# A change to a kernel

A Trainium2 kernel in raw Bass. Each change is traced through the code before it is run; then its result is given, and at the end why.

## The inputs

From the reference program:

~~~python
D_MODEL = 1024
BATCH = 1
SEQ = 1024
DEPTH = 2
RET_HEADS = 4
RET_DK = 128
RET_DV = 256
RET_CHUNK = 128
RET_THETA = 10000.0
DIL_HEADS = 8
DIL_HD = 64
DIL_PAIRS = ((128, 1), (512, 4), (2048, 16))
DIL_BLOCK = 128
ROPE_THETA = 500000.0
ROPE_DIMS = DIL_HD // 4
GDN_HEADS = 8
GDN_DK = 128
GDN_DV = 128
GDN_CHUNK = 64
GDN_CONV = 4
D_FF = 2816
FFN_CONV = 3
DN_ALPHA = (2.0 * DEPTH) ** 0.25
DN_BETA = (8.0 * DEPTH) ** -0.25
EPS = 1e-5
N_EVEN = (DEPTH + 1) // 2
N_ODD = DEPTH // 2
RET_QK_W = RET_HEADS * RET_DK
RET_V_W = RET_HEADS * RET_DV
DIL_W = DIL_HEADS * DIL_HD
EV_IN = 2 * RET_QK_W + 2 * RET_V_W + 3 * DIL_W
EV_MIX = RET_V_W + DIL_W
GDN_W = GDN_HEADS * GDN_DK
OD_IN = 4 * GDN_W + 2 * GDN_HEADS
kernel_name = "hybrid_retention_dilated_gdn_deepnorm"
F32 = jnp.float32
_drawn_inputs = setup_inputs
def setup_inputs(seed: int = 0) -> dict:
    key = jax.random.key(seed)
    ks = jax.random.split(key, 20)
    nrm = lambda kk, shape, scale: jax.random.normal(kk, shape, F32) * scale
    x = nrm(ks[0], (BATCH, SEQ, D_MODEL), 1.0)
    start = jax.random.randint(ks[1], (BATCH, 1), 0, 4096, dtype=jnp.int32)
    positions = start + jnp.arange(SEQ, dtype=jnp.int32)[None, :]
    ev_w_in = nrm(ks[2], (N_EVEN, D_MODEL, EV_IN), D_MODEL ** -0.5)
    ev_w_out = nrm(ks[3], (N_EVEN, EV_MIX, D_MODEL), EV_MIX ** -0.5 * DN_BETA)
    od_w_in = nrm(ks[4], (N_ODD, D_MODEL, OD_IN), D_MODEL ** -0.5)
    od_conv_w = nrm(ks[5], (N_ODD, GDN_CONV, 3 * GDN_W), GDN_CONV ** -0.5)
    od_a_log = jnp.log(jax.random.uniform(ks[6], (N_ODD, GDN_HEADS), F32, 1.0, 16.0))
    dt = jnp.exp(jax.random.uniform(ks[7], (N_ODD, GDN_HEADS), F32, math.log(1e-3), math.log(1e-1)))
    od_dt_bias = dt + jnp.log(-jnp.expm1(-dt))
    od_norm_w = 1.0 + nrm(ks[8], (N_ODD, GDN_DV), 0.02)
    od_w_out = nrm(ks[9], (N_ODD, GDN_W, D_MODEL), GDN_W ** -0.5 * DN_BETA)
    ffn_w_up = nrm(ks[10], (DEPTH, D_MODEL, 2 * D_FF), D_MODEL ** -0.5)
    ffn_conv_w = nrm(ks[11], (DEPTH, FFN_CONV, 2 * D_FF), FFN_CONV ** -0.5)
    ffn_conv_b = nrm(ks[12], (DEPTH, 2 * D_FF), 0.01)
    ffn_w_down = nrm(ks[13], (DEPTH, D_FF, D_MODEL), D_FF ** -0.5 * DN_BETA)
    ln1_g = 1.0 + nrm(ks[14], (DEPTH, D_MODEL), 0.02)
    ln1_b = nrm(ks[15], (DEPTH, D_MODEL), 0.01)
    ln2_g = 1.0 + nrm(ks[16], (DEPTH, D_MODEL), 0.02)
    ln2_b = nrm(ks[17], (DEPTH, D_MODEL), 0.01)
    return {"x": x, "positions": positions, "ev_w_in": ev_w_in, "ev_w_out": ev_w_out,
            "od_w_in": od_w_in, "od_conv_w": od_conv_w, "od_a_log": od_a_log,
            "od_dt_bias": od_dt_bias, "od_norm_w": od_norm_w, "od_w_out": od_w_out,
            "ffn_w_up": ffn_w_up, "ffn_conv_w": ffn_conv_w, "ffn_conv_b": ffn_conv_b,
            "ffn_w_down": ffn_w_down, "ln1_g": ln1_g, "ln1_b": ln1_b,
            "ln2_g": ln2_g, "ln2_b": ln2_b}
def setup_inputs(seed=0):
    import zlib
    import numpy as np
    out = dict(_drawn_inputs(seed))
    spreads = {}
    factors = {'od_norm_w': 24.525, 'ffn_conv_b': 8.0, 'ln1_b': 3.571, 'ln2_b': 3.768}
    for name, (base, spread) in spreads.items():
        noise = np.random.default_rng([zlib.crc32(name.encode()), seed]).standard_normal(out[name].shape)
        drawn = base * np.exp(spread * noise) if base else spread * noise
        out[name] = __import__('jax').numpy.asarray(drawn.astype(out[name].dtype))
    for name, factor in factors.items():
        out[name] = (out[name] * factor).astype(out[name].dtype)
    return out
~~~

## The kernel

This version passes the check below. Parts that the changes do not touch are left out, as marked.

~~~python
from contextlib import ExitStack
import numpy as np
import concourse.bass as bass
import concourse.mybir as mybir
from concourse.alu_op_type import AluOpType as ALU
P = 128
SEQ = 1024
D = 1024
TT = SEQ // P
KD = D // P
NB = 512
HALF_T = TT // 2
HALF = SEQ // 2
# ... lines 14 to 42 left out
    def sem(self, name):
        self.sems.append(self.nc.alloc_semaphore(name=f"{self.prefix}_{name}"))
        return self.sems[-1]
# ... lines 46 to 54 left out
class Beside:
    def __init__(self, **steps):
        self.steps = steps
    def run(self, name, eng):
        if name in self.steps:
            self.steps[name](eng)
class Ahead:
    def __init__(self, sc, name, place, cuts, sources, n_in):
        self.place, self.sources = place, sources
        self.w_in = [sc.sem(f"{name}_w_in{s}") for s in range(n_in)]
# ... lines 65 to 68 left out
    def load(self, sp):
        width = 2 * D // len(self.sources)
        for i, source in enumerate(self.sources):
            sp.dma_start(self.place[2][:, i * width:(i + 1) * width], source).then_inc(self.w_in[i], 16)
    def split_hi(self, act):
        hi, lo, raw = self.place
        for sem in self.w_in[:len(self.sources)]:
# ... lines 76 to 98 left out
class OpeningWeights:
    def __init__(self, top, name, place, w):
        self.hi, self.lo, self.raw = (part.rearrange("p (k n) -> p k n", n=HALF) for part in place)
        self.w = w
        self.w_in = [top.sem(f"{name}_w_open{s}") for s in range(2)]
        self.w_hi_done, self.w_lo_done = top.sem(f"{name}_w_hi_done"), top.sem(f"{name}_w_lo_done")
    def load(self, sp):
        for s in range(2):
            sp.dma_start(self.raw[:, 2 * s:2 * s + 2], self.w[:, 2 * s:2 * s + 2, 0:HALF]).then_inc(self.w_in[s], 16)
    def split_hi(self, act):
        for s in range(2):
            act.wait_ge(self.w_in[s], 16)
            act.copy(self.hi[:, 2 * s:2 * s + 2], self.raw[:, 2 * s:2 * s + 2]).then_inc(self.w_hi_done, 1)
    def split_lo(self, dve):
        for s in range(2):
            cut = slice(2 * s, 2 * s + 2)
            dve.wait_ge(self.w_hi_done, s + 1)
            dve.tensor_tensor(self.lo[:, cut], self.raw[:, cut], f32(self.hi[:, cut]), ALU.subtract).then_inc(self.w_lo_done, 1)
# ... lines 117 to 133 left out
class Late:
# ... lines 135 to 184 left out
    def wait_hi_copied(self, eng):
        eng.wait_ge(self.hi_copied, TT - self.FIRST)
    def wait_copied(self, eng):
        eng.wait_ge(self.raw_copied, TT - self.FIRST)
# ... lines 189 to 193 left out
    def wait_stored(self, eng):
        eng.wait_ge(self.stored, 32)
# ... lines 196 to 271 left out
def project_tokens(nc, name, xhi, xlo, w, n_tiles, out, x_dram=None, beside=None, func=ACT.Copy,
                   stored=None, first=None, places=None):
    with ExitStack() as ctx:
        sc = Scope(nc, ctx, name)
# ... lines 276 to 284 left out
        w_in = first.w_in if first else [sc.sem(f"w_in{s}") for s in range(2)]
# ... lines 286 to 292 left out
        KH = KD // 2
# ... lines 294 to 305 left out
        def _(sp):
            def load_w(n, s):
                sp.wait_ge(lo_ready, KD * n + KH * (s + 1))
                sp.dma_start(w_raw[:, s * KH:(s + 1) * KH, :],
                             w[ds(n, 1), :, s * KH:(s + 1) * KH, :].rearrange("a p k n -> p (a k) n")
                             ).then_inc(w_in[s], 16)
# ... lines 312 to 328 left out
        def _(act):
# ... lines 330 to 335 left out
            def split_hi(n, with_x=False, done=0):
                for k in range(done, KD):
                    if k % KH == 0:
                        act.wait_ge(w_in[k // KH], 16 * n + 16)
# ... lines 340 to 427 left out
def project_pairs(nc, name, xhi, xlo, w, n_tiles, out, x_dram, beside, stored, chunk, factor, cos, sin, ident):
    KH = KD // 2
# ... lines 430 to 432 left out
    with ExitStack() as ctx:
        sc = Scope(nc, ctx, name)
# ... lines 435 to 443 left out
        w_in = [sc.sem(f"w_in{b}") for b in range(4)]
# ... lines 445 to 477 left out
        def _(sp):
            def load_w(n, s, place, b):
                sp.dma_start(place, w[n, :, s * KH:(s + 1) * KH, :]).then_inc(w_in[b], 16)
# ... lines 481 to 584 left out
        def _(act):
# ... lines 586 to 593 left out
            def split_hi(g, i):
# ... lines 595 to 599 left out
                if i < 2:
                    act.wait_ge(w_in[i], 16 * (g + 2))
                elif i == 6:
                    act.wait_ge(w_in[3], 16 * (g + 1))
# ... lines 604 to 622 left out
            for k in range(KD):
                if k % KH == 0:
                    act.wait_ge(w_in[k // KH], 16)
# ... lines 626 to 641 left out
            for g in range(GROUPS):
                for i in range(ORDER):
                    if i < ORDER - 1:
                        split_hi(g, i + 1)
                    elif g + 1 < GROUPS:
# ... lines 647 to 654 left out
        def _(dve):
# ... lines 656 to 677 left out
            def first_sums(g):
                for b in range(2, 4):
                    dve.wait_ge(w_in[b], 16 * (g + 1))
# ... lines 681 to 689 left out
            def add(g, i):
                p = ORDER * g + i
                for t in range(HALF_T):
                    if i == 1:
                        kept, made, side = stage, ORDER * g + 1, 1
                        dve.wait_ge(copied, 4 * HALF_T * g + t + 1)
                    elif i == 4:
                        kept, made, side = stage, ORDER * g + 3, 3
                        dve.wait_ge(copied, 4 * HALF_T * g + 2 * HALF_T + t + 1)
                    else:
                        kept, made, side = u2, ORDER * g + 5, 5
                        dve.wait_ge(copied, 4 * HALF_T * g + HALF_T + t + 1)
                    dve.wait_ge(prod_done, HALF_T * made + t + 1)
                    dve.tensor_tensor(kept[:, t], kept[:, t], banks(g, side)[:, t], ALU.add).then_inc(added, 1)
# ... lines 704 to 720 left out
            for g in range(GROUPS):
                for i in range(ORDER):
                    if i < ORDER - 1:
                        split_lo(g, i + 1)
                    elif g + 1 < GROUPS:
# ... lines 726 to 748 left out
def ffn_up(nc, kept, xhi, xlo, x_raw, w_raw, w, taps_dram, h_dram, h_stored, first, places, following, rows, ident, late=None):
    KH = KD // 2
# ... lines 751 to 753 left out
    with ExitStack() as ctx:
        sc = Scope(nc, ctx, kept.prefix + "_tiles")
        c, conv, h = (x_raw[:, 2 * n:2 * n + 2] for n in range(3))
        sums = x_raw[:, 6:8].rearrange("p a (k n) -> p (a k) n", n=P).rearrange("p (i k) n -> p i k n", k=KH)
        taps = kept.sbuf("taps", [P, KF, 2, FFN_CONV + 1])
        kept.sbuf("align", [P, 16])
# ... lines 760 to 765 left out
        first_in, first_hi, first_lo = first.w_in[0], first.hi_ready, first.lo_ready
# ... lines 767 to 777 left out
        c11_done, c12_done, c21_done, c22_done = (kept.sem(f"c{e}_done") for e in (11, 12, 21, 22))
        tap_done = kept.sem("tap_done")
        tap_added = kept.sem("tap_added")
        gate_done = kept.sem("gate_done")
        up_done = kept.sem("up_done")
        h_done = kept.sem("h_done")
# ... lines 784 to 810 left out
        def last_tap(act, j, g):
            if j < PLAIN:
                act.wait_ge(evicted, 2 * j + g + 1)
            elif g == 0:
# ... lines 815 to 1165 left out
def project_out(nc, name, a, k_tiles, w, resid, gain, bias, ident, out, hi=None, place=None,
                first=None, following=None, rows=None, a_stored=None, lead=None, raw=None, spread=False, more=None):
    with ExitStack() as ctx:
        sc = Scope(nc, ctx, name)
# ... lines 1170 to 1196 left out
        w_in = first.w_in if first else [sc.sem(f"w_in{s}") for s in range(2)]
# ... lines 1198 to 1234 left out
        def raws(e):
# ... lines 1236 to 1242 left out
            return a_from, w_raw[:, e // 2], a_landed, w_in[e // 2], 16 * (2 * KP - ENDING // 2 + 1)
# ... lines 1244 to 1248 left out
        def wait_finished(eng, t):
            if beside(t):
                eng.wait_ge(finished[1], besides.index(t) + 1)
            else:
                eng.wait_ge(finished[0], in_turn(t))
# ... lines 1254 to 1257 left out
        def _(sp):
# ... lines 1259 to 1261 left out
            def load(step, k, s, hf):
                sp.wait_ge(lo_ready, 2 * step + 2)
                sp.dma_start(w_raw[:, s], w[ds(k, 1)].rearrange("a p n -> (a p) n")).then_inc(w_in[s], 16)
# ... lines 1265 to 1269 left out
            if rows:
                for s in range(2):
                    sp.wait_ge(lo_ready, 7 + s)
                    sp.wait_ge(a_stored[s], 16 * (KP - 1))
# ... lines 1274 to 1283 left out
            if rows:
                for s in range(2):
                    sp.wait_ge(a_stored[s], 16 * KP)
# ... lines 1287 to 1309 left out
        def _(act):
# ... lines 1311 to 1316 left out
            for hf in range(2):
                with act.Fori(1 if first and hf == 0 else 0, KP - hf * ENDING // 2) as i:
                    for s in range(2):
# ... lines 1320 to 1324 left out
                        act.wait_ge(w_in[s], 16 * (hf * KP + i) + 16)
# ... lines 1326 to 1430 left out
        def _(dve):
# ... lines 1432 to 1462 left out
                dve.tensor_scalar(rstd[:, t], mean_var[:, t, 1:2], EPS, None, ALU.add).then_inc(rstd_ready, 1)
            def centre(t):
                dve.wait_ge(moments, t + 1)
                dve.scalar_tensor_tensor(out=y[:, t], in0=y[:, t], scalar=mean_var[:, t, 0:1], in1=gain_b[:],
                                         op0=ALU.subtract, op1=ALU.mult).then_inc(centred, 1)
            def finish(t):
                dve.wait_ge(centred, in_turn(t))
                dve.wait_ge(rstd_done, t + 1)
                dve.scalar_tensor_tensor(out=y[:, t], in0=y[:, t], scalar=rstd[:, t], in1=bias_b[:],
                                         op0=ALU.mult, op1=ALU.add).then_inc(finished[0], 1)
            if lead:
                lead.run("vector", dve)
            if first and not rows:
                for s in range(2):
                    dve.wait_ge(hi_ready, s + 3)
                    dve.tensor_tensor(a_lo[:, s], a_part(s, s, 0), f32(a_hi[:, s]), ALU.subtract).then_inc(lo_ready, 1)
            with dve.Fori(1 if first else 0, KP) as i:
                for s in range(2):
                    split_lo(0, 2 * i + s, s)
            split_lo(1, 0, 0)
            dve.wait_ge(resid_in, 16 * TT)
            dve.wait_ge(affine_in, 32)
            for t in range(HALF_T):
                add_resid(t)
            for k in range(1, PEELED):
                split_lo(1, k, k % 2)
                if k <= 2:
                    tile_moments(2 * k - 2)
                    tile_moments(2 * k - 1)
                elif k <= 2 + HALF_T:
                    centre(k - 3)
                    finish(k - 3)
            if KP - ENDING // 2 > PEELED // 2:
                with dve.Fori(PEELED // 2, KP - ENDING // 2) as i:
                    for s in range(2):
                        split_lo(1, 2 * i + s, s)
            for e in range(ENDING):
                split_lo_ending(e)
            if following:
                following.split_lo(dve)
            if spread or more:
                for t in range(HALF_T, OWN):
                    add_resid(t)
                    tile_moments(t)
                    centre(t)
                    finish(t)
            else:
                add_resid(HALF_T)
                for t in range(HALF_T, TT):
                    if t + 1 < TT:
                        add_resid(t + 1)
                    tile_moments(t)
                for t in range(HALF_T, TT):
                    if not beside(t):
                        centre(t)
                        finish(t)
        @block.gpsimd
        def _(pool):
            pool.wait_ge(power_set, 1)
            for t in range(OWN):
                pool.wait_ge(rstd_ready, t + 1)
                pool.tensor_tensor(rstd[:, t], rstd[:, t], power[:], ALU.pow).then_inc(rstd_done, 1)
                if beside(t):
                    i = besides.index(t)
                    pool.wait_ge(rstd_done, t + 1)
                    pool.tensor_tensor(shift[:, i], mean_var[:, t, 0:1], rstd[:, t], ALU.mult).then_inc(shifted, 1)
                    pool.wait_ge(shifted, i + 1)
                    pool.tensor_scalar(shift[:, i], shift[:, i], -1.0, None, ALU.mult).then_inc(nmr_done, 1)
            pool.wait_ge(affine_in, 32)
            for i, t in enumerate(besides):
                pool.wait_ge(normed, i + 1)
                pool.tensor_tensor(y[:, t], y[:, t], gain_b[:], ALU.mult).then_inc(scaled, 1)
                pool.wait_ge(scaled, i + 1)
                pool.tensor_tensor(y[:, t], y[:, t], bias_b[:], ALU.add).then_inc(finished[1], 1)
        if more:
            return Late(y, gain_b, bias_b, stats, mean_var, rstd, power, ident, out, hi, raw, sums(TT - 1))
def project_blocks(nc, name, w, resid, gain, bias, out, one, first, rows, a_stored, lead, lent):
    KH = KF // 2
    BLOCKS = (KH + 1) // 2
    ORDER = 7
    CHUNKS = ORDER * BLOCKS
    ENDING = 3
    P1, P7, P6, P4, P5, P2, P3 = range(ORDER)
    with ExitStack() as ctx:
        sc = Scope(nc, ctx, name)
        a_kept = sc.sbuf("a_kept", [P, KH, HALF])
        w_kept = sc.sbuf("w_kept", [P, KH, HALF])
        a_raw = sc.sbuf("a_raw", [P, KH, HALF])
        hi_own, lo_own = (sc.sbuf(f"{part}_own", [P, 2 * D], F32R) for part in ("hi", "lo"))
        y = sc.sbuf("y", [P, TT, D])
        stats = sc.sbuf("stats", [P, TT, 2, 6])
        mean_var = sc.sbuf("mean_var", [P, TT, 2])
        rstd = sc.sbuf("rstd", [P, TT, 1])
        power = sc.sbuf("power", [P, 1])
        acc = sc.psum("acc", [P, 2, HALF_T, NB])
        w_ring = lent[:, 0:4].rearrange("p e (k n) -> p e k n", n=HALF)
        gain_b, bias_b = lent[:, 6], lent[:, 7]
        a_kept_in, w_kept_in, a_in = ([sc.sem(f"{part}_in{j}") for j in range(BLOCKS)] for part in ("a_kept", "w_kept", "a"))
        w_in = [sc.sem(f"w_in{e}") for e in range(4)]
        left_in, whole_in, right_in = sc.sem("left_in"), sc.sem("whole_in"), sc.sem("right_in")
        affine_in = sc.sem("affine_in")
        power_set = sc.sem("power_set")
        a_hi_done, a_lo_done, w_hi_done, w_lo_done = rows.a_hi_done, rows.a_lo_done, first.w_hi_done, first.w_lo_done
        a_sum, w_sum = sc.sem("a_sum"), sc.sem("w_sum")
        used = sc.sem("used")
        tile_done = sc.sem("tile_done")
        added = sc.sem("added")
        stats_done, moments = sc.sem("stats_done"), sc.sem("moments")
        rstd_ready, rstd_done = sc.sem("rstd_ready"), sc.sem("rstd_done")
        centred, finished = sc.sem("centred"), sc.sem("finished")
        stored = sc.sem("stored")
        dram = rows.dram
        LEFT, RIGHT = slice(0, NB), slice(NB, 2 * NB)
        FIRST_TOKS, LAST_TOKS = slice(0, HALF), slice(HALF, SEQ)
        def block(c):
            i, s = divmod(c, BLOCKS)
            return (s - 1) % BLOCKS if i == P3 else s
        def size(j):
            return min(2, KH - 2 * j)
        def kept(x, j):
            return x[:, 2 * j:2 * j + size(j)]
        def ring(q, j):
            return w_ring[:, q % 4, 0:size(j)]
        def ring_of(c):
            i, s = divmod(c, BLOCKS)
            return 2 * s + 1 if i == P7 else BLOCKS * (2 + (P4, P5, P2, P3).index(i)) + s
        def slot(c):
            s = c % 4
            if s < 2:
                cut = slice(2 * s, 2 * s + 2)
                return rows.hi[:, cut], rows.lo[:, cut], first.hi[:, cut], first.lo[:, cut]
            hi, lo = (part.rearrange("p (x k n) -> p x k n", x=2, n=HALF) for part in (one[:2] if s == 2 else (hi_own, lo_own)))
            return hi[:, 0], lo[:, 0], hi[:, 1], lo[:, 1]
        def a_source(c):
            i, j = c // BLOCKS, block(c)
            return kept(a_raw if i in (P4, P5, P2) else a_kept, j)
        def w_source(c):
            i, j = c // BLOCKS, block(c)
            return kept(w_kept, j) if i in (P1, P6) else ring(ring_of(c), j)
        def tile(n, t):
            half, cols = ((1, LEFT), (0, RIGHT), (0, LEFT), (0, LEFT), (0, RIGHT), (1, LEFT), (1, RIGHT))[n]
            return y[:, HALF_T * half + t, cols]
        def wait_ring(eng, q):
            eng.wait_ge(w_in[q % 4], 16 * (q // 4 + 1))
        code = ctx.enter_context(nc.Block())
        @code.sync
        def _(sp):
            def load_a_kept(j):
                sp.dma_start(kept(a_kept, j), dram[:, 2 * j:2 * j + size(j), LAST_TOKS]).then_inc(a_kept_in[j], 16)
            def load_w_kept(j):
                sp.dma_start(kept(w_kept, j), w[:, 2 * j:2 * j + size(j), LEFT]).then_inc(w_kept_in[j], 16)
            def load_a(use, j):
                if use == 1:
                    sp.wait_ge(a_sum, j + 1)
                if use > 1:
                    sp.wait_ge(a_lo_done, BLOCKS * (P4 if use == 2 else P5) + j + 1)
                k = 2 * j + (0, KH, 0, KH)[use]
                toks = (FIRST_TOKS, FIRST_TOKS, LAST_TOKS, LAST_TOKS)[use]
                sp.dma_start(kept(a_raw, j), dram[:, k:k + size(j), toks]).then_inc(a_in[j], 16)
            def load_ring(q):
                if 4 <= q < 4 + 2 * BLOCKS:
                    sp.wait_ge(w_sum, q - 3)
                    if q % 2:
                        sp.wait_ge(w_lo_done, BLOCKS * P7 + (q - 4) // 2 + 1)
                elif q >= 4:
                    sp.wait_ge(w_lo_done, BLOCKS * P4 + q - 4 - 2 * BLOCKS + 1)
                if q < 2 * BLOCKS:
                    j, down, cols = q // 2, (KH, 0)[q % 2], RIGHT
                else:
                    n, s = divmod(q - 2 * BLOCKS, BLOCKS)
                    j = block(BLOCKS * (P4, P5, P2, P3)[n] + s)
                    down, cols = KH, (LEFT, RIGHT, LEFT, RIGHT)[n]
                k = 2 * j + down
                sp.dma_start(ring(q, j), w[:, k:k + size(j), cols]).then_inc(w_in[q % 4], 16)
            for s in range(2):
                sp.wait_ge(a_stored[s], 16 * (BLOCKS))
            for j in range(2, BLOCKS):
                load_a_kept(j)
                load_w_kept(j)
            for j in range(2):
                load_a_kept(j)
                load_a(0, j)
            lead.run("sync", sp)
            for j in range(2):
                load_ring(2 * j)
                load_ring(2 * j + 1)
                load_w_kept(j)
            for j in range(2, BLOCKS):
                load_a(0, j)
            for t in range(HALF_T, TT):
                sp.dma_start(y[:, t, LEFT], resid[t * P:(t + 1) * P, LEFT]).then_inc(left_in, 16)
            for q in range(4, 2 * BLOCKS):
                load_ring(q)
            for t in range(HALF_T):
                sp.dma_start(y[:, t], resid[t * P:(t + 1) * P, :]).then_inc(whole_in, 16)
            for s in range(2):
                sp.wait_ge(a_stored[s], 16 * KH)
            for j in range(BLOCKS):
                load_a(1, j)
            for q in range(2 * BLOCKS, 2 * BLOCKS + 4):
                load_ring(q)
            sp.dma_start(gain_b, gain.broadcast_to([P, D])).then_inc(affine_in, 16)
            sp.dma_start(bias_b, bias.broadcast_to([P, D])).then_inc(affine_in, 16)
            for t in range(HALF_T, TT):
                sp.dma_start(y[:, t, RIGHT], resid[t * P:(t + 1) * P, RIGHT]).then_inc(right_in, 16)
            for use in (2, 3):
                for j in range(BLOCKS):
                    load_ring(2 * BLOCKS + 4 + BLOCKS * (use - 2) + j)
                    load_a(use, j)
            for q in range(4 * BLOCKS + 4, 6 * BLOCKS):
                load_ring(q)
            for t in range(TT):
                sp.wait_ge(finished, t + 1)
                sp.dma_start(out[t * P:(t + 1) * P, :], y[:, t]).then_inc(stored, 16)
            sp.wait_ge(stored, 16 * TT)
        @code.scalar
        def _(act):
            def split_a(c):
                i, j = c // BLOCKS, block(c)
                if c >= 4:
                    act.wait_ge(used, c - 3)
                if i == P1:
                    act.wait_ge(a_kept_in[j], 16)
                elif i in (P4, P2):
                    act.wait_ge(a_in[j], 32 if i == P4 else 64)
                else:
                    act.wait_ge(a_sum, BLOCKS * (P7, P6, P5, P3).index(i) + j + 1)
                act.copy(slot(c)[0][:, 0:size(j)], a_source(c)).then_inc(a_hi_done, 1)
            def split_w(c):
                i, j = c // BLOCKS, block(c)
                if i == P1:
                    act.wait_ge(w_kept_in[j], 16)
                elif i in (P7, P6):
                    act.wait_ge(w_sum, 2 * j + (1 if i == P7 else 2))
                elif i in (P4, P5):
                    act.wait_ge(w_sum, 2 * BLOCKS + BLOCKS * (P4, P5).index(i) + j + 1)
                else:
                    wait_ring(act, ring_of(c))
                act.copy(slot(c)[2][:, 0:size(j)], w_source(c)).then_inc(w_hi_done, 1)
            lead.run("scalar", act)
            for c in range(2, CHUNKS):
                split_a(c)
                split_w(c)
        @code.tensor
        def _(pe):
            def bank(i, t):
                return acc[:, 0 if i in (P1, P6, P5, P3) else 1, t]
            def ready(c):
                pe.wait_ge(a_lo_done, c + 1)
                pe.wait_ge(w_lo_done, c + 1)
            def room(i, t):
                if i >= 2:
                    pe.wait_ge(added, HALF_T * (i - 2) + t + 1)
            def step(c, k, t):
                i, s = divmod(c, BLOCKS)
                ah, al, wh, wl = (part[:, k] for part in slot(c))
                opens = i in (P1, P7, P2)
                tok = slice(t * P, (t + 1) * P)
                begins = opens and s == 0 and k == 0
                ends = s == BLOCKS - 1 and k == size(block(c)) - 1
                pe.matmul(bank(i, t), ah[:, tok], wh, start=begins, stop=False, skip_group_check=not opens)
                pe.matmul(bank(i, t), ah[:, tok], wl, start=False, stop=False, skip_group_check=not opens)
                return pe.matmul(bank(i, t), al[:, tok], wh, start=False, stop=ends, skip_group_check=not opens)
            for c in range(CHUNKS - ENDING):
                ready(c)
                for k in range(size(block(c))):
                    for t in range(HALF_T):
                        if c % BLOCKS == 0 and k == 0:
                            room(c // BLOCKS, t)
                        mm = step(c, k, t)
                mm.then_inc(used, 1)
            for t in range(HALF_T):
                for c in range(CHUNKS - ENDING, CHUNKS):
                    if t == 0:
                        ready(c)
                    for k in range(size(block(c))):
                        mm = step(c, k, t)
                mm.then_inc(tile_done, 1)
        @code.vector
        def _(dve):
            dve.memset(power[:], -0.5).then_inc(power_set, 1)
            def sum_a(i, j):
                n = (P7, P6, P5, P2).index(i)
                if i == P7:
                    dve.wait_ge(a_kept_in[j], 16)
                if n > 0:
                    dve.wait_ge(a_sum, BLOCKS * (n - 1) + j + 1)
                dve.wait_ge(a_in[j], 16 * (n + 1))
                of, held = kept(a_kept, j), kept(a_raw, j)
                if i == P7:
                    if j > 1:
                        dve.wait_ge(a_lo_done, BLOCKS * P1 + j + 1)
                    dve.tensor_tensor(of, of, held, ALU.subtract).then_inc(a_sum, 1)
                elif i == P6:
                    dve.wait_ge(a_lo_done, BLOCKS * P7 + j + 1)
                    dve.tensor_tensor(of, held, of, ALU.subtract).then_inc(a_sum, 1)
                elif i == P5:
# ... lines 1760 to 1765 stand in the diff
                dve.tensor_tensor(al, a_source(c), f32(ah), ALU.subtract).then_inc(a_lo_done, 1)
                dve.wait_ge(w_hi_done, c + 1)
                dve.tensor_tensor(wl, w_source(c), f32(wh), ALU.subtract).then_inc(w_lo_done, 1)
            def add(n, t):
                if n == P3:
                    dve.wait_ge(tile_done, t + 1)
                else:
                    dve.wait_ge(used, BLOCKS * (n + 1))
                if n == P1:
                    dve.wait_ge(left_in, 16 * HALF_T)
                if n == P7:
                    dve.wait_ge(whole_in, 16 * HALF_T)
                if n == P3:
                    dve.wait_ge(right_in, 16 * HALF_T)
                total = acc[:, 0 if n in (P1, P6, P5, P3) else 1, t]
                if n in (P4, P5, P2):
                    dve.wait_ge(added, HALF_T * {P4: P6, P5: P7, P2: P1}[n] + t + 1)
                    dve.tensor_tensor(tile(n, t), tile(n, t), total, ALU.add).then_inc(added, 1)
                else:
                    dve.scalar_tensor_tensor(out=tile(n, t), in0=tile(n, t), scalar=DN_ALPHA, in1=total,
                                             op0=ALU.mult, op1=ALU.add).then_inc(added, 1)
            def half_stats(t, b):
                dve.bn_stats(stats[:, t, b], y[:, t, b * NB:(b + 1) * NB]).then_inc(stats_done, 1)
            def tile_moments(t, count):
                dve.wait_ge(stats_done, count)
                dve.bn_aggr(mean_var[:, t], stats[:, t].rearrange("p b c -> p (b c)")).then_inc(moments, 1)
                dve.wait_ge(moments, t + 1)
                dve.tensor_scalar(rstd[:, t], mean_var[:, t, 1:2], EPS, None, ALU.add).then_inc(rstd_ready, 1)
            def centre(t):
                dve.wait_ge(moments, t + 1)
                dve.scalar_tensor_tensor(out=y[:, t], in0=y[:, t], scalar=mean_var[:, t, 0:1], in1=gain_b,
                                         op0=ALU.subtract, op1=ALU.mult).then_inc(centred, 1)
            def finish(t):
                dve.wait_ge(centred, t + 1)
                dve.wait_ge(rstd_done, t + 1)
                dve.scalar_tensor_tensor(out=y[:, t], in0=y[:, t], scalar=rstd[:, t], in1=bias_b,
                                         op0=ALU.mult, op1=ALU.add).then_inc(finished, 1)
            lead.run("vector", dve)
            for c in range(2, CHUNKS):
                i, s = divmod(c, BLOCKS)
# ... lines 1806 to 1811 stand in the diff
                if i > P1 and s in (3, 4):
                    for t in (2 * s - 6, 2 * s - 5):
                        add(i - 1, t)
                if c in (BLOCKS * P3 - 1, BLOCKS * P3):
                    early = 0 if c < BLOCKS * P3 else 2
                    for t in (early, early + 1):
                        dve.wait_ge(added, HALF_T * P5 + t + 1)
                        for b in range(2):
                            half_stats(t, b)
                        tile_moments(t, 2 * t + 2)
                if c in (BLOCKS * P3 + 1, BLOCKS * P3 + 2):
                    if c == BLOCKS * P3 + 1:
                        dve.wait_ge(affine_in, 32)
                    centre(c - BLOCKS * P3 - 1)
                    finish(c - BLOCKS * P3 - 1)
            for t in range(2, HALF_T):
                centre(t)
                finish(t)
            for t in range(HALF_T):
                dve.wait_ge(added, HALF_T * P2 + t + 1)
                half_stats(HALF_T + t, 0)
            for t in range(HALF_T, TT):
                add(P3, t - HALF_T)
                dve.wait_ge(added, HALF_T * (P3 - 1) + t + 1)
                half_stats(t, 1)
                tile_moments(t, 2 * HALF_T + t + 1)
                centre(t)
# ... lines 1839 to 1859 stand in the diff
                pool.tensor_tensor(rstd[:, t], rstd[:, t], power[:], ALU.pow).then_inc(rstd_done, 1)
def project_heads(nc, name, a, w, resid, gain, bias, ident, out, hi, raw, place, first, following, held, a_held):
    ENDING = 4
    STEPS = 2 * KD - ENDING
    EARLY, OWN = Late.FIRST, TT - 1
    PLACE = (0, 0, 0, 1, 0, 1)
    with ExitStack() as ctx:
        sc = Scope(nc, ctx, name)
        w_raw = sc.sbuf("w_raw", [P, 2, D])
        w_hi, w_lo = (part.rearrange("p (s n) -> p s n", s=2) for part in place[:2])
        w_held_hi, w_held_lo = held
        a_held_hi, a_held_lo = a_held
        a_hi = sc.sbuf("a_hi", [P, 2, HALF], F32R)
        a_lo = sc.sbuf("a_lo", [P, 2, HALF], F32R)
        y = sc.sbuf("y", [P, TT, D])
        gain_b = sc.sbuf("gain_b", [P, D])
        bias_b = sc.sbuf("bias_b", [P, D])
        stats = sc.sbuf("stats", [P, TT, 2, 6])
        mean_var = sc.sbuf("mean_var", [P, TT, 2])
        rstd = sc.sbuf("rstd", [P, TT, 1])
        power = sc.sbuf("power", [P, 1])
        acc = sc.psum("acc", [P, HALF_T, 2, NB])
        w_in = [sc.sem(f"w_in{s}") for s in range(2)]
        resid_in = sc.sem("resid_in")
        affine_in = sc.sem("affine_in")
        power_set = sc.sem("power_set")
        a_hi_done, a_lo_done = sc.sem("a_hi_done"), sc.sem("a_lo_done")
        w_hi_done, w_lo_done = sc.sem("w_hi_done"), sc.sem("w_lo_done")
        held_hi_done, held_lo_done = sc.sem("held_hi_done"), sc.sem("held_lo_done")
        step_done = sc.sem("step_done")
        tile_done = sc.sem("tile_done")
        summed = sc.sem("summed")
        stats_done = sc.sem("stats_done")
        moments = sc.sem("moments")
        rstd_ready, rstd_done = sc.sem("rstd_ready"), sc.sem("rstd_done")
        centred, finished = sc.sem("centred"), sc.sem("finished")
        turned, raw_copied = sc.sem("turned"), sc.sem("raw_copied")
        stored = sc.sem("stored")
        loads = [2, 3, 4, 5, 6, 7, 0, 1, 2, 3]
        def sums(t):
            return acc[:, t % HALF_T].rearrange("p b n -> p (b n)")
        def turned_ps(t):
            return sums(PLACE[t]).rearrange("p (k t) -> p k t", t=P)
        def half(step):
            return slice(0, HALF) if step < KD else slice(HALF, SEQ)
        def weights(step):
            k = step % KD
            if k >= ENDING:
                return w_held_hi[:, k - ENDING], w_held_lo[:, k - ENDING]
            return w_hi[:, k % 2], w_lo[:, k % 2]
        block = ctx.enter_context(nc.Block())
        @block.sync
        def _(sp):
            def load_w(i):
                if i >= 2:
                    sp.wait_ge(w_lo_done, i - 1)
                sp.dma_start(w_raw[:, i % 2], w[loads[i]]).then_inc(w_in[i % 2], 16)
            load_w(0)
            load_w(1)
            for t in range(2):
                sp.dma_start(y[:, t], resid[t * P:(t + 1) * P, :]).then_inc(resid_in, 16)
            for i in range(2, 5):
                load_w(i)
                for t in (2 * i - 2, 2 * i - 1):
                    sp.dma_start(y[:, t], resid[t * P:(t + 1) * P, :]).then_inc(resid_in, 16)
            sp.dma_start(gain_b[:], gain.broadcast_to([P, D])).then_inc(affine_in, 16)
            sp.dma_start(bias_b[:], bias.broadcast_to([P, D])).then_inc(affine_in, 16)
            following.load(sp)
            for i in range(5, len(loads)):
                load_w(i)
            for t in range(OWN - 1):
                sp.wait_ge(finished, t + 1)
                sp.dma_start(out[t * P:(t + 1) * P, :], y[:, t]).then_inc(stored, 16)
            sp.wait_ge(stored, 16 * (OWN - 1))
        @block.scalar
        def _(act):
            def split_a(step):
                if step == KD + 1:
                    act.wait_ge(tile_done, HALF_T)
                elif step >= 2:
                    act.wait_ge(step_done, step - 1 if step < KD + 1 else step - 2)
                act.copy(a_hi[:, step % 2], a[:, step % KD, half(step)]).then_inc(a_hi_done, 1)
            def split_w(step):
                i = step - 2
                act.wait_ge(w_in[i % 2], 16 * (i // 2 + 1))
# ... lines 1945 to 1961 left out
        def _(pe):
            keep_busy(pe, acc[:, HALF_T - 1, 1, 0:P], ident, 8)
            def operands_ready(step):
# ... lines 1965 to 1967 left out
                else:
                    pe.wait_ge(w_lo_done, step - 1)
# ... lines 1970 to 2021 left out
        def _(dve):
# ... lines 2023 to 2027 left out
            def split_w(step):
                i = step - 2
                dve.wait_ge(w_hi_done, i + 1)
                dve.tensor_tensor(weights(step)[1], w_raw[:, i % 2], f32(weights(step)[0]), ALU.subtract).then_inc(w_lo_done, 1)
# ... lines 2032 to 2151 left out
def by_pairs(eng, body):
    with eng.Fori(0, TT // 2 - 1) as i:
# ... lines 2154 to 2157 left out
def by_chunks(eng, body):
    body(0, 0, False, True, True)
    body(1, 1, True, True, True)
    with eng.Fori(1, TT // 2 - 1) as i:
# ... lines 2162 to 2172 left out
        sc = Scope(nc, ctx, "ret")
# ... lines 2174 to 2451 left out
        sc = Scope(nc, ctx, "dil")
# ... lines 2453 to 2733 left out
def conv_tokens(nc, name, xhi, xlo, x_raw, w_raw, w, taps_dram, ident, n_tiles, feat, out, sumsq, first, places, following, stored, late):
    QK, Q = 2 * GDN_HEADS, GDN_HEADS
    KH = KD // 2
# ... lines 2737 to 2743 left out
    with ExitStack() as ctx:
        sc = Scope(nc, ctx, name)
# ... lines 2746 to 2929 left out
        def _(act):
# ... lines 2931 to 2959 left out
            def last_tap(j, g):
# ... lines 2961 to 2963 left out
                elif g == 0:
# ... lines 2965 to 3189 left out
def project_gate(nc, name, xhi, xlo, differences, w, out, beside, stored, first, places, over, kv_stored, chunk, feat, kv, gc_rows,
                 delta_consts, ident):
    KH = KD // 2
    ORDER = 7
    with ExitStack() as ctx:
        sc = Scope(nc, ctx, name)
        b11, b21 = (sc.sbuf(f"raw{n}", [P, KH, NB]) for n in (11, 21))
        kept = sc.sbuf("kept", [P, HALF_T, NB])
# ... lines 3198 to 3202 left out
        w_in = {n: sc.sem(f"w_in{n}") for n in (11, 21, 12, 22)}
# ... lines 3204 to 3209 left out
        other = beside(Scope(nc, ctx, f"{name}_beside"), [acc[:, 1, 2], acc[:, 1, 3], kept[:, 0]])
# ... lines 3211 to 3213 left out
        def source(p):
            return (None, b21, kept, b12, b11, b22, b21)[p]
# ... lines 3216 to 3227 left out
        def _(sp):
            other.run("loads", sp)
            for n, place, tile, c in ((21, b21, 0, 1), (12, b12, 1, 0), (11, b11, 0, 0), (22, b22, 1, 1)):
                sp.dma_start(place[:], w[tile, :, chunks[c], :]).then_inc(w_in[n], 16)
            for i, (h, n, place) in enumerate(((0, 0, stage), (1, 1, stage), (0, 1, kept), (1, 0, stage))):
# ... lines 3233 to 3282 left out
        def _(act):
            def split_hi(p):
                if p >= 2:
                    act.wait_ge(prod_done, HALF_T * (p - 1))
                if p in (1, 5):
                    act.wait_ge(w_in[21 if p == 1 else 22], 16)
# ... lines 3289 to 3292 left out
            def keep(p, tiles):
# ... lines 3294 to 3298 left out
                for t in tiles:
                    act.wait_ge(prod_done, HALF_T * p + t + 1)
                    act.copy((kept if p == 2 else stage)[:, t], banks(p)[:, t]).then_inc(copied, 1)
            def silu(i):
                place = kept if i == 2 else stage
# ... lines 3304 to 3332 left out
        def _(dve):
# ... lines 3334 to 3337 left out
            def add(i):
                place, p, n_copied, made = ((stage, 1, 1, 1), (stage, 3, 3, 3), (kept, 5, 2, 5))[i]
# ... lines 3340 to 3348 left out
            for n in (11, 12, 22):
                dve.wait_ge(w_in[n], 16)
            dve.tensor_tensor(b12[:], b11[:], b12[:], ALU.subtract).then_inc(w_summed, 1)
            dve.wait_ge(w_summed, 1)
            dve.tensor_tensor(kept[:], b22[:], b12[:], ALU.subtract).then_inc(w_summed, 1)
# ... lines 3354 to 3356 left out
            dve.tensor_tensor(b11[:], kept[:], b11[:], ALU.add).then_inc(w_summed, 1)
            dve.wait_ge(lo_ready, KH)
            dve.wait_ge(hi_ready, KH)
            dve.tensor_tensor(b21[:], b21[:], kept[:], ALU.subtract).then_inc(w_summed, 1)
# ... lines 3361 to 3370 left out
def project_decay(sc, lent, xhi, xlo, w_dram, a_log, dt_bias, upper, ident, gates, sumsq, gc_rows):
# ... lines 3372 to 3381 left out
    shared = lent[2][0:4 * H]
# ... lines 3383 to 3385 left out
    both = lent[0][:, 0:TT * 4 * H].rearrange("p (t h) -> p t h", t=TT)
    acc = sc.sbuf("acc", [P, TT, 2 * H])
    sums, whole = (lent[1][:, i * TT * H:(i + 1) * TT * H] for i in range(2))
    turned_sums = lent[1][0:TT * H, 2 * TT * H:2 * TT * H + P]
# ... lines 3390 to 3407 left out
    def project(pe):
        pe.wait_ge(split, 2)
        def part(hf, ks, opening, last):
            tok = slice(hf * HALF, (hf + 1) * HALF)
            for k in ks:
                pe.matmul(lent[hf][0:4 * H], w_both[:, k], xhi[:, k, tok], start=(opening and k == ks[0]), stop=False,
                          skip_group_check=not opening)
                mm = pe.matmul(lent[hf][0:2 * H], w_hi[:, k], xlo[:, k, tok], start=False, stop=(last and k == ks[-1]),
# ... lines 3416 to 3463 left out
    def gate_steps(dve):
# ... lines 3465 to 3471 left out
        dve.tensor_copy(shared, lent[0][0:4 * H]).then_inc(shared_copied, 1)
        dve.wait_ge(shared_copied, 1)
        dve.wait_ge(rows_done, 1)
        dve.tensor_tensor(rows[:, HALF:SEQ], lent[1][0:4 * H], shared, ALU.add).then_inc(rows_copied, 1)
        dve.wait_ge(rows_done, 2)
        dve.tensor_copy(rows[:, 0:HALF], lent[0][0:4 * H]).then_inc(rows_copied, 1)
# ... lines 3478 to 3532 left out
def delta_rule(nc, feat, kv, gc_rows, gate_dram, norm_w, upper, ident, gates, gate_stored, kv_stored, a, following, chunk):
# ... lines 3534 to 3539 left out
    with ExitStack() as ctx:
        sc = Scope(nc, ctx, "gdn")
# ... lines 3542 to 3650 left out
        def _(pe):
# ... lines 3652 to 3745 left out
            def turn_out(n):
# ... lines 3747 to 3749 left out
                elif n + 2 == TT:
# ... lines 3751 to 4073 left out
def build(nc, t, out):
# ... lines 4075 to 4087 left out
        sc = Scope(nc, ctx, name)
# ... lines 4089 to 4098 left out
        sc = Scope(nc, ctx, name)
# ... lines 4100 to 4107 left out
        sc = Scope(nc, ctx, name)
# ... lines 4109 to 4117 left out
        sc = Scope(nc, ctx, name)
# ... lines 4119 to 4123 left out
        sc = Scope(nc, ctx, name)
# ... lines 4125 to 4130 left out
    with ExitStack() as top_ctx:
# ... lines 4132 to 4178 left out
        with ExitStack() as x2_ctx:
# ... lines 4180 to 4183 left out
            late = project_out(nc, "ffn0_down", None, KF, k_rows(t["ffn_down0"]), x1, t["ln2_g"][0:1], t["ln2_b"][0:1],
                               ident, x2, x2_hi, place=two, first=down_first, following=qkv_first,
                               rows=rows, a_stored=h_stored[0], lead=rest, raw=mixed[:, 0:KD], more=more)
# ... lines 4187 to 4190 left out
            project_gate(nc, "odd_gate", x2_hi, x2_lo, differences, t["od_w_gate"], gate,
                         lambda sc, lent: project_decay(sc, lent, x2_hi, x2_lo, t["od_w_ba"], t["od_a_log"],
# ... lines 4193 to 4270 left out
~~~

## The check

Each version is built for the chip and then run in the instruction-level simulator with its race detector on. The run must end, and the outputs must be finite and agree with the reference within bounds. A version can fail by a data race, a semaphore race, a deadlock, NaN or inf, wrong values, a read of memory that it has not written, or a refusal by the build. The simulator fills memory that was never written with NaN and refuses most reads of bytes that still belong to an earlier tile.

## Change 1, to the kernel above

~~~diff
--- before.py
+++ after.py
@@ -1760,6 +1760,19 @@
                     dve.tensor_tensor(held, of, held, ALU.add).then_inc(a_sum, 1)
                 else:
                     dve.tensor_tensor(of, held, of, ALU.subtract).then_inc(a_sum, 1)
+            def first_sums_w(j):
+                dve.wait_ge(w_in[2 * j % 4], 16 * (2 * j // 4 + 1))
+                dve.wait_ge(w_in[(2 * j + 1) % 4], 16 * (2 * j // 4 + 1))
+                dve.tensor_tensor(ring(2 * j + 1, j), ring(2 * j, j), ring(2 * j + 1, j), ALU.subtract).then_inc(w_sum, 1)
+                dve.wait_ge(w_sum, 2 * j + 1)
+                dve.wait_ge(w_kept_in[j], 16)
+                dve.wait_ge(w_lo_done, BLOCKS * P1 + j + 1)
+                dve.tensor_tensor(kept(w_kept, j), kept(w_kept, j), ring(2 * j + 1, j), ALU.add).then_inc(w_sum, 1)
+            def sum_w(i, j):
+                q = BLOCKS * (2 if i == P4 else 3) + j
+                wait_ring(dve, q)
+                dve.wait_ge(w_sum, 2 * j + 2)
+                dve.tensor_tensor(ring(q, j), ring(q, j), kept(w_kept, j), ALU.subtract).then_inc(w_sum, 1)
             def split_lo(c):
                 ah, al, wh, wl = (part[:, 0:size(block(c))] for part in slot(c))
                 dve.wait_ge(a_hi_done, c + 1)
@@ -1806,6 +1819,10 @@
                 after, j = divmod(c + 2, BLOCKS)
                 if after in (P7, P6, P5):
                     sum_a(after, j)
+                if after == P7:
+                    first_sums_w(j)
+                if after in (P4, P5):
+                    sum_w(after, j)
                 split_lo(c)
                 if i == P2:
                     sum_a(P2, s)
@@ -1839,21 +1856,6 @@
                 finish(t)
         @code.gpsimd
         def _(pool):
-            def sum_w(q, j):
-                wait_ring(pool, q)
-                pool.wait_ge(w_sum, 2 * j + 2)
-                pool.tensor_tensor(ring(q, j), ring(q, j), kept(w_kept, j), ALU.subtract).then_inc(w_sum, 1)
-            for j in range(BLOCKS):
-                wait_ring(pool, 2 * j)
-                wait_ring(pool, 2 * j + 1)
-                pool.tensor_tensor(ring(2 * j + 1, j), ring(2 * j, j), ring(2 * j + 1, j), ALU.subtract).then_inc(w_sum, 1)
-                pool.wait_ge(w_sum, 2 * j + 1)
-                pool.wait_ge(w_kept_in[j], 16)
-                pool.wait_ge(w_lo_done, BLOCKS * P1 + j + 1)
-                pool.tensor_tensor(kept(w_kept, j), kept(w_kept, j), ring(2 * j + 1, j), ALU.add).then_inc(w_sum, 1)
-            for n in range(2):
-                for j in range(BLOCKS):
-                    sum_w(BLOCKS * (2 + n) + j, j)
             pool.wait_ge(power_set, 1)
             for t in range(TT):
                 pool.wait_ge(rstd_ready, t + 1)
~~~

### Trace

1. The diff, hunk by hunk.
 - Hunk 1 adds `first_sums_w(j)` and `sum_w(i, j)` on the vector queue. They touch `w_ring` through `ring`, `w_kept`, and the semaphores `w_in`, `w_kept_in`, `w_sum` and `w_lo_done`.
 - Hunk 2 calls them in the vector chunk loop, after `sum_a(after, j)` and before `split_lo(c)`.
 - Hunk 3 removes the same sums from the gpsimd queue, which now begins at `pool.wait_ge(power_set, 1)`.

2. Constants. D_FF is 2816 and P is 128, so KF = 22, KH = 11, BLOCKS = (11+1)//2 = 6 and CHUNKS = 42. The line `P1, P7, P6, P4, P5, P2, P3 = range(ORDER)` gives P1=0, P7=1, P6=2, P4=3, P5=4, P2=5, P3=6. `size(j)` is 2 for j=0..4 and 1 for j=5.

3. Are the new operands legal? All of them are SBUF tiles over 128 partitions: `ring` is a view of `lent`, and `w_kept` is an SBUF allocation. Both inputs are read over full partition tiles, and the arithmetic is the same subtract and add as before. The two inputs and the output keep the shape [128, size(j), 512]. Nothing here touches PSUM, and no SBUF is added.

4. Do the new waits name the right loads? In `first_sums_w(j)`, q = 2j and q = 2j+1 use entries `2 * j % 4` and `(2 * j + 1) % 4` at the value 16*(2*j//4+1).
 - j=0: `w_in[0]` and `w_in[1]` at 16.
 - j=1: entries 2 and 3 at 16.
 - j=2: entries 0 and 1 at 32.
 - j=5: q=10 and 11, entries 2 and 3 at 48.
 Since 2j is even, (2j+1)//4 equals 2j//4, so the values agree with `wait_ring`.

5. First trips of the vector loop, `for c in range(2, CHUNKS)` with `after, j = divmod(c + 2, BLOCKS)`.
 - c=2: (0,4), so no sums; `split_lo(2)` follows.
 - c=3: (0,5), likewise.
 - c=4: (1,0), so `sum_a(P7,0)`, then `first_sums_w(0)`. This needs ring loads 0 and 1, which have no lo-wait because q<4. Its last wait is `w_lo_done` ≥ 1, a chunk of the opening pair. It raises `w_sum` to 2, and `split_lo(4)` follows.
 - c=5: (1,1), so `first_sums_w(1)` needs ring loads 2 and 3 and `w_lo_done` ≥ 2. `w_sum` becomes 4, then `split_lo(5)` follows.

6. What is the count of `w_lo_done` here? The semaphore is `first.w_lo_done`. `OpeningWeights.split_lo` adds two, for chunks 0 and 1, and each `split_lo(c)` adds one. After `split_lo(5)` it stands at 6. The tensor queue's `pe.wait_ge(w_lo_done, c + 1)` uses the same numbering, so value 7 is reached only by `split_lo(6)`.

7. Trip c=6: divmod(8,6) = (1,2), so the queue order is `sum_a(P7, 2)`, `first_sums_w(2)`, `split_lo(6)`. `first_sums_w(2)` waits for `w_in[0]` ≥ 32, the load q=4, and `w_in[1]` ≥ 32, the load q=5. Can both arrive before `split_lo(6)` runs?
 - `load_ring(4)` waits for `w_sum` ≥ 1, already met. Being even, it has no further wait, so it can land.
 - `load_ring(5)` waits for `w_sum` ≥ 2, already met, and then, because `q % 2` is 1, takes `sp.wait_ge(w_lo_done, BLOCKS * P7 + (q - 4) // 2 + 1)`. The value is 6 + 0 + 1 = 7.
 By step 6, 7 needs `split_lo(6)`, which stands behind `first_sums_w(2)` on the vector queue. The Trainium skill says the Vector queue is strict FIFO, so it cannot be pulled ahead.

8. Could another route supply the missing value? `w_in[1]` receives increments only from q = 1, 5, 9 and so on; after q=1 it stands at 16. The sync queue issues `for q in range(4, 2 * BLOCKS)` in order and is stopped at q=5, so q=9 cannot fill in. The only incrementers of `w_lo_done` printed are the opening `split_lo` and the vector `split_lo(c)`. Scalar can copy the hi part of chunk 6 once `w_sum` ≥ 1, but that raises only `w_hi_done`. The tensor queue then stops at `ready(6)`. The cycle is therefore closed: vector waits for load 5, and load 5 waits for the vector split of chunk 6.

9. Is the wait on 7 a true need of slot 1? `ring_of(6)` is 2*0+1 = 1, so the split of chunk 6 reads ring entry 1, whose slot load 5 overwrites. The load must come after that split. In the old code the pool queue did the waiting for load 5 while vector was free to run `split_lo(6)`; with the sums on the vector queue that independence is gone.

10. Does an earlier wait stop vector first, or might c=6 be met with other help? `sum_a(P7, 2)` needs `a_kept_in[2]`, `a_in[2]` ≥ 16 and, for j>1, `w`-independent `a_lo_done` ≥ 3. Chunk 2 supplied that at c=2, and the a loads are issued before ring load 4. It passes, so the stall is at `w_in[1]`.

11. The later calls, briefly. `sum_w(P4, 0)` at c=16 uses q=12, and `sum_w(P4, 4)` at c=20 uses q=16. The latter's load waits for `w_lo_done` ≥ 18+0+1 = 19, given by `split_lo(18)`, two trips earlier. `sum_w(P5, 0)` at c=22 uses q=18, whose load needs 21, supplied at c=20. These would not form a cycle; only the odd ring loads of the P7 sums run too close.

12. The removed pool block: its waits on `w_in`, `w_sum`, `w_kept_in` and `w_lo_done` all reappear on vector. `w_lo_done` ≥ `BLOCKS * P1 + j + 1` still guards the overwrite of `w_kept`, and the RAW waits on `w_sum` (2j+1, 2j+2) are kept. No race appears in those accesses before the stall.

13. Weighing: the one fault found is the cycle at c=6, and it does not depend on timing, since it rests only on queue order and fixed counts. No race or wrong value is seen earlier. The forecast is a hang in `project_blocks`, with vector waiting in `first_sums_w(2)` for `w_in[1]` ≥ 32 and sync waiting in `load_ring(5)` for `w_lo_done` ≥ 7.

Verdict before the run: it deadlocks (chance of passing: 2 in 100).

### Result

The version deadlocked.

~~~text
DeadlockException: Deadlock detected!
simulate(): machine quiescent with 15 timeline(s) still parked — deadlock:
  Core 0: DVE waits for SP, SP waits for DVE.
  The program has branches, so an instruction said to be still to come may never run.
  Core 0: DVE is stuck at I-28850 (TensorTensor, kernel.py:1766): ffn1_down_w_in1 (Sem187) is 16
~~~

## Trying a fix

Steps 7 and 8 found this. DVE stands in `first_sums_w(2)` with `ffn1_down_w_in1` at 16 against 32, while `load_ring(5)` needs `w_lo_done` 7 from the queued-behind `split_lo(6)`. The repair must run each P7 sum behind its trip's split.

~~~diff
--- before.py
+++ after.py
@@ -1820,9 +1820,9 @@
                 if after in (P7, P6, P5):
                     sum_a(after, j)
-                if after == P7:
-                    first_sums_w(j)
                 if after in (P4, P5):
                     sum_w(after, j)
                 split_lo(c)
+                if after == P7:
+                    first_sums_w(j)
                 if i == P2:
                     sum_a(P2, s)
~~~

Loads 5, 7, 9 and 11 need `w_lo_done` 7, 8, 9 and 10, now supplied by `split_lo(6)` to `split_lo(9)` just before the sums that read them. `split_lo(6)` needs only `w_sum` 1 through scalar, raised at c=4, and later P7 splits keep that two-trip lead. The P4 and P5 ring loads are also supplied at least two trips ahead. The remaining risk is a second cycle or race in left-out lines; none shows in the printed counts. Chance of passing: 92 in 100.

The patched version passed the check.

The pass confirms that the cycle is gone, with the sums still on vector; the patched version was not run on a chip. The patch cures the fault. "must run each P7 sum behind" is too strong: j=0 and j=1 read loads 0 to 3, which have no such wait. "needs only `w_sum` 1" is false: `split_a(6)` also waits for `used` 3 and `a_sum` 1.

## Why change 1 failed

The rule comes from the code's counts and from the skill's statement that VectorE is a strict FIFO: a wait ahead of `split_lo(6)` cannot rest on that split. In the kernel before the change the same odd-load wait stood, but the pool queue waited for load 5 while vector ran on. A chip would hang too, because the cycle rests on queue order and fixed counts (not run on a chip).

The trace in hindsight. Steps 7 and 8 decided it, and both hold on a recount. Step 2 takes KF = 22 from D_FF, though its definition in the kernel is left out; the cycle does not depend on it, since chunk `BLOCKS` meets j=2 for any value of `BLOCKS` above 3. Step 11 on the later `sum_w` calls recounts correctly: q=16 needs 19 and q=18 needs 21, both supplied two trips earlier. The first run stopped before those calls; the patched version ran through them with `sum_w` unmoved and passed, which agrees with steps 11 and 12.

To carry over. When work moves from one in-order queue to another, check each load it waits for: if that load's slot is freed only by a later instruction on the new queue, or by one that depends on it, the queue stops unless that instruction moves ahead of the wait, the ring is made deeper or the waiting work stays on another queue. Recount the freeing semaphore at the first reused slot.
